# A change to a kernel

A Trainium2 kernel in Tile for eight cores. Each change is traced through the code before it is run; then its result is given, and at the end why.

## The inputs

From the reference program:

~~~python
D_MODEL = 1024
BATCH = 1
SEQ = 512
DEPTH = 1
GRID_W = 64
CTX_LEN = 256
D_MIX = D_MODEL
D_REC = D_MIX // 2
D_ATT = D_MIX - D_REC
HEAD_DIM = 64
N_ATT_HEADS = D_ATT // HEAD_DIM
N_REC_BLOCKS = 8
REC_BLOCK = D_REC // N_REC_BLOCKS
CONV_W = 4
CONV_PAD_LEFT = 2
LRU_C = 8.0
WIN_ROWS = 8
WIN_COLS = 16
D_FF = 2816
N_MOD = 9
RES_W_FFN = 0.5
EPS = 1e-6
NEG_INF = -1e30
C_RG = D_REC
C_Q = 2 * D_REC
C_K = C_Q + D_ATT
C_V = C_K + D_ATT
D_IN = C_V + D_ATT
kernel_name = "hybrid_rglru_natten_macaron_dit_layer"
_drawn_inputs = setup_float32
def setup_float32(seed: int = 0) -> dict:
    key = jax.random.key(0)
    ks = jax.random.split(key, 24)
    nrm = jax.random.normal
    f32 = jnp.float32
    lam_u = jax.random.uniform(ks[20], (DEPTH, 2, D_REC), f32, 0.9, 0.999)
    a0 = lam_u ** (1.0 / LRU_C)
    return {
        "x": nrm(ks[0], (BATCH, SEQ, D_MODEL), f32),
        "c": nrm(ks[1], (BATCH, D_MODEL), f32),
        "ctx": nrm(ks[2], (BATCH, CTX_LEN, D_MODEL), f32),
        "c_ctx": nrm(ks[3], (D_MODEL,), f32),
        "w_mod": nrm(ks[4], (DEPTH, D_MODEL, N_MOD * D_MODEL), f32) * D_MODEL ** -0.5,
        "b_mod": nrm(ks[5], (DEPTH, N_MOD * D_MODEL), f32) * 0.02,
        "norm_pre": 1.0 + 0.05 * nrm(ks[6], (DEPTH, 3, D_MODEL), f32),
        "norm_post": 1.0 + 0.05 * nrm(ks[7], (DEPTH, 3, D_MODEL), f32),
        "ffn1_w_gu": nrm(ks[8], (DEPTH, D_MODEL, 2 * D_FF), f32) * D_MODEL ** -0.5,
        "ffn1_w_down": nrm(ks[9], (DEPTH, D_FF, D_MODEL), f32) * D_FF ** -0.5,
        "ffn2_w_gu": nrm(ks[10], (DEPTH, D_MODEL, 2 * D_FF), f32) * D_MODEL ** -0.5,
        "ffn2_w_down": nrm(ks[11], (DEPTH, D_FF, D_MODEL), f32) * D_FF ** -0.5,
        "w_in": nrm(ks[12], (DEPTH, D_MODEL, D_IN), f32) * D_MODEL ** -0.5,
        "w_out": nrm(ks[13], (DEPTH, D_MIX, D_MODEL), f32) * D_MIX ** -0.5,
        "conv_w": nrm(ks[14], (DEPTH, CONV_W, D_REC), f32) * CONV_W ** -0.5,
        "conv_b": nrm(ks[15], (DEPTH, D_REC), f32) * 0.02,
        "lru_wa": nrm(ks[16], (DEPTH, 2, N_REC_BLOCKS, REC_BLOCK, REC_BLOCK), f32) * REC_BLOCK ** -0.5,
        "lru_ba": nrm(ks[17], (DEPTH, 2, D_REC), f32) * 0.02,
        "lru_wx": nrm(ks[18], (DEPTH, 2, N_REC_BLOCKS, REC_BLOCK, REC_BLOCK), f32) * REC_BLOCK ** -0.5,
        "lru_bx": nrm(ks[19], (DEPTH, 2, D_REC), f32) * 0.02,
        "lru_lambda": jnp.log(a0) - jnp.log1p(-a0),
        "na_rpb": nrm(ks[21], (DEPTH, N_ATT_HEADS, 2 * WIN_ROWS - 1, 2 * WIN_COLS - 1), f32) * 0.1,
    }
def setup_float32(seed=0):
    import zlib
    import numpy as np
    out = dict(_drawn_inputs(seed))
    spreads = {}
    factors = {'conv_b': 3.67, 'lru_ba': 49.223, 'lru_bx': 8.0, 'na_rpb': 50.909}
    for name, (base, spread) in spreads.items():
        noise = np.random.default_rng([zlib.crc32(name.encode()), seed]).standard_normal(out[name].shape)
        drawn = base * np.exp(spread * noise) if base else spread * noise
        out[name] = __import__('jax').numpy.asarray(drawn.astype(out[name].dtype))
    for name, factor in factors.items():
        out[name] = (out[name] * factor).astype(out[name].dtype)
    return out
def setup_inputs():
    return {k: jnp.asarray(v).astype(jnp.bfloat16) for k, v in setup_float32(0).items()}
~~~

## The kernel

This version passes the check below.

~~~python
import numpy as np
import concourse.bass as bass
from concourse import mybir
BF = mybir.dt.bfloat16
F32 = mybir.dt.float32
AF = mybir.ActivationFunctionType
OP = mybir.AluOpType
AX = mybir.AxisListType
GROUPS = [list(range(8))]
ALL = ("core_a", "core_b", "hbm")
DFF = 352
EPS = 1e-6
def input_shard_spec():
    return {
        "x": (None, ALL, None),
        "ctx": (None, ALL, None),
        "ffn1_w_down": (None, ALL, None),
        "ffn2_w_down": (None, ALL, None),
        "conv_w": (None, None, ALL),
        "conv_b": (None, ALL),
        "lru_wa": (None, None, ALL, None, None),
        "lru_wx": (None, None, ALL, None, None),
        "lru_ba": (None, None, ALL),
        "lru_bx": (None, None, ALL),
        "lru_lambda": (None, None, ALL),
        "na_rpb": (None, ALL, None, None),
    }
def _consts():
    import ml_dtypes
    bf = ml_dtypes.bfloat16
    eye = np.eye(128, dtype=bf)
    anti = np.ascontiguousarray(np.eye(128)[::-1]).astype(bf)
    masks = np.zeros((128, 3, 8, 32), np.float32)
    for p in range(128):
        c = 15 - (p % 16)
        for b, lo in enumerate((max(c, 8), c, min(c, 8))):
            m = np.full(32, -1e30, np.float32)
            m[lo : lo + 16] = 0.0
            masks[p, b] = m
    return eye, anti, masks.astype(bf).reshape(128, 768)
def kernel(tc, ins, outs):
    nc = tc.nc
    T, V, S, G, SP = nc.tensor, nc.vector, nc.scalar, nc.gpsimd, nc.sync
    out = outs[0]
    pid = SP.partition_id()
    eye_np, anti_np, masks_np = _consts()
    eye_d = nc.inline_tensor(eye_np, name="eye_const")
    anti_d = nc.inline_tensor(anti_np, name="anti_const")
    mask_d = nc.inline_tensor(masks_np, name="mask_const")
    from contextlib import ExitStack
    es = ExitStack()
    with es:
        ET = mybir.EngineType
        es.enter_context(tc.manual_schedule(engines={ET.PE, ET.Activation, ET.DVE, ET.SP}))
        sb = es.enter_context(tc.sbuf_pool(name="sb", bufs=1))
        wk = es.enter_context(tc.sbuf_pool(name="wk", bufs=2))
        pf = es.enter_context(tc.psum_pool(name="pf", bufs=6))
        pt = es.enter_context(tc.psum_pool(name="pt", bufs=2))
        dr = es.enter_context(tc.tile_pool(name="dr", bufs=1, space=bass.MemoryType.DRAM))
        def st(shape, dt, name, tag=None):
            return sb.tile(shape, dt, name=name, tag=tag or name)
        SYNC = mybir.DependencyInfo(mybir.DependencyClass.Sync, mybir.DependencyReason.DATA)
        def table(name):
            S.preload_act_table_set(name)
        LNEXP = "natural_log_exp_and_others"
        TANH = "exp_and_others"
        SILU = "silu_and_others"
        xo = st([96, 1024], BF, "xo")
        eye = st([128, 128], BF, "eye")
        ct = st([128, 2, 8], BF, "ct")
        SP.dma_start(out=xo[0:64, :], in_=ins["x"][0])
        S.dma_start(out=eye[:], in_=eye_d[:, :])
        S.dma_start(out=xo[64:96, :], in_=ins["ctx"][0])
        S.dma_start(out=ct[:, 0, :], in_=ins["c"].rearrange("o (p k) -> (o p) k", k=8))
        S.dma_start(out=ct[:, 1, :], in_=ins["c_ctx"].rearrange("(p k) -> p k", k=8))
        wm = ins["w_mod"][0].rearrange("(p k) c -> p k c", k=8)
        wm1 = st([128, 8, 256], BF, "wm1")
        SP.dma_start(out=wm1[:], in_=wm[:, :, bass.ds(pid * 256, 256)])
        vec = st([120, 128], BF, "vec")
        SP.dma_start(out=vec[0:72, :], in_=ins["b_mod"].rearrange("o (t p) -> (o t) p", p=128))
        SP.dma_start(out=vec[72:96, :], in_=ins["norm_pre"].rearrange("o i (k p) -> (o i k) p", p=128))
        SP.dma_start(out=vec[96:120, :], in_=ins["norm_post"].rearrange("o i (k p) -> (o i k) p", p=128))
        gu, dn = [], []
        for f in (1, 2):
            gu.append(st([128, 8, 2 * DFF], BF, f"gu{f}"))
            dn.append(st([128, 3, 1024], BF, f"dn{f}"))
        def load_gu(i):
            src = ins[f"ffn{i+1}_w_gu"][0].rearrange("(k p) c -> p k c", p=128)
            return [
                SP.dma_start(
                    out=gu[i][:, k0 : k0 + 4, h * DFF : (h + 1) * DFF],
                    in_=src[:, k0 : k0 + 4, bass.ds(pid * DFF + h * 2816, DFF)],
                )
                for h in range(2)
                for k0 in (0, 4)
            ]
        def load_dn(i):
            src = ins[f"ffn{i+1}_w_down"][0]
            return [
                SP.dma_start(out=dn[i][:, 0:2, :], in_=src[0:256, :].rearrange("(k p) d -> p k d", p=128)),
                SP.dma_start(out=dn[i][0:96, 2, :], in_=src[256:352, :]),
            ]
        gate_loads = load_gu(0)
        ones = st([128, 128], BF, "ones")
        V.memset(ones[:], 1.0 / 1024)
        epst = st([128, 1], F32, "epst")
        V.memset(epst[:], EPS)
        tiny = st([128, 1], F32, "tiny")
        V.memset(tiny[:], 1e-18)
        wm2 = st([128, 8, 1024], BF, "wm2", "wm2")
        win = st([128, 8, 320], BF, "win")
        prm = st([128, 8], BF, "prm")
        wab = st([128, 2, 128], BF, "wab")
        V.memset(wab[:], 0.0)
        anti = st([128, 128], BF, "anti")
        msk = st([128, 3, 256], BF, "msk")
        zz = st([1, 64], BF, "zz")
        V.memset(zz[:], 0.0)
        bias = st([128, 8, 32], BF, "bias")
        wout = st([128, 8, 1024], BF, "wout")
        r1 = dr.tile([1, 512], BF, name="r1")
        r2 = dr.tile([1, 15 * 16 * 32], BF, name="r2")
        r1a, r2a = r1[:], r2[:]
        def load_vectors():
            with nc.allow_non_contiguous_dma(reason="tiny per-channel vectors"):
                for j, nme in enumerate(("lru_ba", "lru_bx", "lru_lambda")):
                    S.dma_start(out=prm[:, j : j + 1], in_=ins[nme].rearrange("o d (c u) -> (o d c) u", u=1))
                for d in range(2):
                    S.dma_start(out=prm[d * 64 : d * 64 + 64, 3:4], in_=ins["conv_b"].rearrange("o (c u) -> (o c) u", u=1))
                S.dma_start(out=prm[0:64, 4:8], in_=ins["conv_w"][0].rearrange("k c -> c k"))
        def load_bias(step):
            if step == 0:
                SP.dma_start(out=r1[0:1, 0:8], in_=zz[0:1, 0:8])
                SP.dma_start(out=r1[0:1, 473:512], in_=zz[0:1, 0:39])
                SP.dma_start(out=r1[0:1, 8:473], in_=ins["na_rpb"].rearrange("o h a b -> o (h a b)"))
            elif step == 1:
                SP.dma_start(
                    out=r2a.rearrange("o (a c j) -> (o a) c j", a=15, c=16),
                    in_=bass.AP(r1a.tensor, r1a.offset, [[31, 15], [1, 16], [1, 32]]),
                )
            else:
                SP.dma_start(out=bias[:], in_=bass.AP(r2a.tensor, r2a.offset, [[32, 128], [512, 8], [1, 32]]))
        def load_mixer():
            load_bias(2)
            SP.dma_start(out=anti[:], in_=anti_d[:, :])
            SP.dma_start(out=msk[:], in_=mask_d[:, :].rearrange("p (b j) -> p b j", b=3))
            for j, nme in enumerate(("lru_wa", "lru_wx")):
                for d in range(2):
                    SP.dma_start(out=wab[d * 64 : d * 64 + 64, j, d * 64 : d * 64 + 64], in_=ins[nme][0, d, 0])
            wi = ins["w_in"][0].rearrange("(k p) c -> p k c", p=128)
            for o, g in enumerate((1, 0, 3, 2, 4)):
                SP.dma_start(out=win[:, :, o * 64 : (o + 1) * 64], in_=wi[:, :, bass.ds(pid * 64 + g * 512, 64)])
        load_bias(0)
        def bck(a, n):
            return a.unsqueeze(2).to_broadcast([128, 8, n])
        def bct(a, n):
            return a.unsqueeze(1).to_broadcast([128, 8, n])
        def sumsq(parts, n):
            ps = pt.tile([128, n], F32, name="prms", tag="ptr")
            k = 0
            for y in parts:
                kk = y.shape[1]
                sq = wk.tile([128, kk, n], BF, name=f"sq{kk}_{n}", bufs=4)
                S.activation(sq[:], y, AF.Square)
                yield
                for j in range(kk):
                    T.matmul(ps[:], lhsT=ones[:], rhs=sq[:, j, :], start=(k == 0), stop=(k == 7))
                    k += 1
            return ps
        def rstd(ps, n):
            l = wk.tile([128, n], F32, name=f"ln{n}", bufs=3)
            S.activation(l[:], ps[:], AF.Ln, bias=epst[:])
            yield
            r = wk.tile([128, n], F32, name=f"rs{n}", bufs=3)
            S.activation(r[:], l[:], AF.Exp, scale=-0.5)
            yield
            return r
        def scaled(parts, g, n):
            z = wk.tile([128, 8, n], F32, name=f"pz{n}", bufs=3)
            k = 0
            for y in parts:
                kk = y.shape[1]
                V.tensor_tensor(z[:, k : k + kk, :], y, g[:, k : k + kk].unsqueeze(2).to_broadcast([128, kk, n]), op=OP.mult)
                k += kk
            return z
        def prenorm(x, n, gs, h):
            gg, sh = gs
            gen = sumsq([x], n)
            next(gen)
            z = scaled([x], gg, n)
            ps = yield from rest(gen)
            yield
            r = yield from rstd(ps, n)
            V.tensor_tensor(z[:], z[:], bct(r[:], n), op=OP.mult)
            yield
            V.tensor_tensor(h, z[:], bck(sh[:], n), op=OP.add)
            yield
        def rest(gen):
            return (yield from gen)
        def postnorm(parts, x, n, g, o):
            gen = sumsq(parts, n)
            for _ in parts:
                next(gen)
            ps = yield from rest(gen)
            yield
            z = scaled(parts, g, n)
            r = yield from rstd(ps, n)
            V.tensor_tensor(z[:], z[:], bct(r[:], n), op=OP.mult)
            yield
            V.tensor_tensor(o, z[:], x, op=OP.add)
            yield
        def run(*tasks):
            todo = [[s, g] for s, g in tasks]
            step = 0
            while todo:
                for t in list(todo):
                    if t[0] <= step:
                        try:
                            next(t[1])
                        except StopIteration:
                            todo.remove(t)
                step += 1
        def mod_tiles(w, n, name):
            ps = pf.tile([128, n, 2], F32, name="pmod", tag="f")
            for t in range(n):
                for k in range(8):
                    T.matmul(ps[:, t, :], lhsT=w[:, k, t * 128 : (t + 1) * 128], rhs=sc[:, :, k],
                             start=(k == 0), stop=(k == 7))
            mine = st([128, 2 * n], F32, name + "m")
            V.tensor_copy(mine[:], ps[:].rearrange("p t v -> p (t v)"))
            return mine
        def mvec(m, v):
            if m < 2:
                return e1[:].rearrange("p r (i v) -> p (r i) v", v=2)[:, m * 8 : m * 8 + 8, v]
            return e2[:].rearrange("p r (i v) -> p (r i) v", v=2)[:, m * 8 - 16 : m * 8 - 8, v]
        def shift_scale(i, v):
            sh = st([128, 8], F32, f"sh{i}{v}")
            V.tensor_tensor(sh[:], mvec(3 * i, v), vecT[:, 24 * i : 24 * i + 8], op=OP.add)
            sl = st([128, 8], F32, f"sl{i}{v}")
            V.tensor_tensor(sl[:], mvec(3 * i + 1, v), vecT[:, 24 * i + 8 : 24 * i + 16], op=OP.add)
            gg = st([128, 8], F32, f"gg{i}{v}")
            V.scalar_tensor_tensor(gg[:], sl[:], 1.0, vecT[:, 72 + 8 * i : 80 + 8 * i], op0=OP.add, op1=OP.mult)
            return gg, sh
        def gate_vec(i, v, rw):
            a = st([128, 8], F32, f"ga{i}{v}")
            V.tensor_tensor(a[:], mvec(3 * i + 2, v), vecT[:, 24 * i + 16 : 24 * i + 24], op=OP.add)
            g = st([128, 8], F32, f"gt{i}{v}")
            V.scalar_tensor_tensor(g[:], a[:], rw, vecT[:, 96 + 8 * i : 104 + 8 * i], op0=OP.mult, op1=OP.mult)
            return g
        def collective(outs_, n):
            return tc.collective(replica_groups=GROUPS, shared_outs=outs_, sems=n)
        def send(cc, i, dst, src, repeat=None, rearrange=None):
            kw = {"repeat": repeat} if repeat else {"rearrange": rearrange}
            inc = cc.remote_dma_broadcast_einops(dst, src, remote_sem=cc.sems[i], **kw)
            cc.wait_inc(cc.sems[i], inc, acquire=[dst])
            return cc.last_trigger.ins
        AGF = "R p f -> S p R f"
        AGK = "R p k t -> S p R k t"
        A2A = "R p S f -> S p R f"
        CH = (("c", slice(64, 96), 1), ("a", slice(0, 32), 0), ("b", slice(32, 64), 0))
        MT = [(0, 128), (128, 128), (256, 96)]
        def half(nm):
            return slice(0, 32) if nm == "a" else slice(32, 64)
        def hdst(nm, h_c, h_l):
            return h_c[:] if nm == "c" else h_l[:, :, :, half(nm)]
        def hview(nm, k, h_c, h_l):
            return h_c[:, :, k, :] if nm == "c" else h_l[:, :, k, half(nm)]
        def gate_up(i, rhs, n, act):
            for m, (o, w) in enumerate(MT):
                ps = pf.tile([128, 2, n], F32, name="pgu", tag="f")
                for h in range(2):
                    for k in range(8):
                        T.matmul(ps[0:w, h, :], lhsT=gu[i][:, k, h * DFF + o : h * DFF + o + w], rhs=rhs(k),
                                 start=(k == 0), stop=(k == 7))
                sg = wk.tile([128, n], BF, name=f"sg{n}")
                S.activation(sg[0:w, :], ps[0:w, 0, :], AF.Silu)
                V.tensor_tensor(act[0:w, m, :], ps[0:w, 1, :], sg[0:w, :], op=OP.mult)
                yield
        def down(i, act, part):
            for f in range(0, 8, 2):
                ps = pf.tile([128, 2, 256], F32, name="pdn", tag="f")
                for j in range(2):
                    for m, (o, w) in enumerate(MT):
                        T.matmul(ps[:, j, :], lhsT=dn[i][0:w, m, (f + j) * 128 : (f + j + 1) * 128],
                                 rhs=act[0:w, m, :], start=(m == 0), stop=(m == 2))
                src = ps[:].rearrange("p j (s t) -> p s j t", s=8)
                if (f // 2) % 2 == 0:
                    V.tensor_copy(part[:, :, f : f + 2, :], src)
                else:
                    S.activation(part[:, :, f : f + 2, :], src, AF.Copy)
                yield
        def down_send(cc, slot, i, act, dst):
            part = wk.tile([128, 8, 8, 32], BF, name="part")
            yield from down(i, act, part)
            send(cc, slot, dst, part[:].rearrange("p s k t -> p s (k t)"), rearrange=A2A)
        def add_parts(rv):
            parts = []
            for q in range(2):
                ps = pf.tile([128, 4, 32], F32, name="prd", tag="f")
                for r in range(8):
                    T.matmul(ps[:].rearrange("p k t -> p (k t)"), lhsT=eye[:], rhs=rv[:, r, q * 128 : q * 128 + 128],
                             start=(r == 0), stop=(r == 7))
                parts.append(ps[:])
            return parts
        table(LNEXP)
        ce = st([128, 16], F32, "ce")
        ctf = ct[:].rearrange("p v k -> p (v k)")
        S.activation(ce[:], ctf, AF.Exp, scale=-1.0)
        V.tensor_scalar(ce[:], ce[:], 1.0, None, op0=OP.add)
        V.reciprocal(ce[:], ce[:])
        sc = st([128, 2, 8], BF, "sc")
        V.tensor_tensor(sc[:].rearrange("p v k -> p (v k)"), ctf, ce[:], op=OP.mult)
        x0 = st([128, 8, 96], F32, "x0")
        e1 = st([128, 8, 4], F32, "mod1e")
        e2 = st([128, 8, 14], F32, "mod2e")
        hc = st([128, 8, 8, 32], BF, "hc")
        hl = st([128, 8, 8, 64], BF, "hl", "hl")
        acts = {nm: st([128, 3, 256], BF, f"act{nm}") for nm in "cab"}
        with collective([e1[:], e2[:], hc[:], hl[:]], 5) as cc:
            for q in range(2):
                px = pt.tile([128, 4, 96], BF, name="ptr")
                for k in range(4):
                    T.transpose(px[:, k, :], xo[:, (4 * q + k) * 128 : (4 * q + k + 1) * 128], eye[0:96, 0:96])
                V.tensor_copy(x0[:, 4 * q : 4 * q + 4, :], px[:])
            m1 = mod_tiles(wm1, 2, "mod1")
            trig = send(cc, 0, e1[:], m1[:], AGF)
            for ld in gate_loads[2:]:
                tc.add_manual_dep(ld.ins, trig.name, SYNC, reason="after the first gather")
            xh = st([128, 8, 96], F32, "xh", "xh")
            hpre = {}
            def first_norm():
                ps = yield from sumsq([x0[:, 0:4, :], x0[:, 4:8, :]], 96)
                r0 = yield from rstd(ps, 96)
                hpre["r"] = r0
            run((0, first_norm()))
            table(SILU)
            load_vectors()
            pv = pt.tile([128, 120], BF, name="ptr")
            T.transpose(pv[:], vec[:], eye[0:120, 0:120])
            vecT = st([128, 120], F32, "vecT")
            V.tensor_copy(vecT[:], pv[:])
            for i, (nm, sl, v) in enumerate(CH):
                V.tensor_tensor(xh[:, :, sl], x0[:, :, sl], bct(hpre["r"][:, sl], 32), op=OP.mult)
                if i != 2:
                    gs0 = shift_scale(0, v)
                t = wk.tile([128, 8, 32], F32, name="pn32")
                V.tensor_tensor(t[:], xh[:, :, sl], bck(gs0[0][:], 32), op=OP.mult)
                h = st([128, 8, 32], BF, f"h0own{nm}")
                V.tensor_tensor(h[:], t[:], bck(gs0[1][:], 32), op=OP.add)
                trig = send(cc, i + 1, hdst(nm, hc, hl), h[:], AGK)
            first = load_dn(0)[0]
            tc.add_manual_dep(first.ins, trig.name, SYNC, reason="after the first gathers")
            load_bias(1)
            SP.dma_start(out=wm2[:, :, 0:896], in_=wm[:, :, bass.ds(pid * 896 + 2048, 896)])
            load_mixer()
            for nm, sl, v in CH[0:2]:
                for _ in gate_up(0, lambda k: hview(nm, k, hc, hl), 256, acts[nm]):
                    pass
            prf = st([128, 8], F32, "prf")
            V.tensor_copy(prf[:, 0:4], prm[:, 0:4])
            V.tensor_copy(prf[0:64, 4:8], prm[0:64, 4:8])
            hb = st([128, 2], F32, "hb")
            V.tensor_scalar(hb[:], prf[:, 0:2], 0.5, None, op0=OP.mult)
            diag = st([64, 4, 128], BF, "diag")
            for j in range(4):
                for d in range(2):
                    V.tensor_scalar(diag[:, j, d * 64 : d * 64 + 64], eye[0:64, 0:64], prf[0:64, 4 + j : 5 + j], None, op0=OP.mult)
            bm = st([128, 3, 4, 8, 16], BF, "bm")
            bsum = st([128, 3, 8, 32], BF, "bsum")
            for b in range(3):
                G.tensor_tensor(bsum[:, b, :, :], bias[:], msk[:, b, :].rearrange("p (r j) -> p r j", j=32), op=OP.add)
            G.memset(bm[:, :, 0:2], -1e30)
            G.memset(bm[:, :, 2:4], 0.0)
            G.tensor_copy(bm[:, 0, 0, :, 0:8], bsum[:, 0, :, 8:16])
            G.tensor_copy(bm[:, 0, 1, :, :], bsum[:, 0, :, 16:32])
            G.tensor_copy(bm[:, 1, 0, :, :], bsum[:, 1, :, 0:16])
            G.tensor_copy(bm[:, 1, 1, :, :], bsum[:, 1, :, 16:32])
            G.tensor_copy(bm[:, 2, 0, :, :], bsum[:, 2, :, 0:16])
            G.tensor_copy(bm[:, 2, 1, :, 8:16], bsum[:, 2, :, 16:24])
            m2 = mod_tiles(wm2, 7, "mod2")
            send(cc, 4, e2[:], m2[:], AGF)
            gub = gate_up(0, lambda k: hview("b", k, hc, hl), 256, acts["b"])
            next(gub)
            gv0 = {v: gate_vec(0, v, 0.5) for v in (1, 0)}
            gs1 = {v: shift_scale(1, v) for v in (1, 0)}
            for _ in gub:
                pass
        h1c = st([128, 8, 8, 32], BF, "h1c", "hc")
        h1l = st([128, 8, 8, 64], BF, "h1l")
        rv = {nm: st([128, 8, 256], BF, f"rv{nm}") for nm in "cab"}
        x1 = {"c": st([128, 8, 32], F32, "x1c")}
        x1l = st([128, 8, 64], F32, "x1l")
        x1["a"], x1["b"] = x1l[:, :, 0:32], x1l[:, :, 32:64]
        x1["c"] = x1["c"][:]
        xpc = st([64, 259], BF, "xpc")
        xpl = st([64, 515], BF, "xpl")
        for t_, n in ((xpc, 256), (xpl, 512)):
            V.memset(t_[:, 0:2], 0.0)
            V.memset(t_[:, n + 2 : n + 3], 0.0)
        gr = st([64, 512], F32, "gr")
        qT = st([64, 4, 8, 16], BF, "qT")
        kc = st([64, 256], BF, "kc")
        kT = st([64, 8, 64], BF, "kT")
        VG = [[(0, 0, 8), (8, 56, 8)], [(0, 8, 16)], [(0, 24, 16)], [(0, 40, 16)]]
        kt = [kT[:].rearrange("p r (g c) -> p r g c", c=8)[:, :, 0::7, :]] + [kT[:, :, 8 + 16 * g : 24 + 16 * g] for g in range(3)]
        vt = [st([64, 8, 16], BF, f"vt{g}") for g in range(4)]
        vtc = st([64, 256], BF, "vtc")
        vl = st([128, 4, 64], BF, "vl")
        vc = st([128, 2, 64], BF, "vc")
        def v_tokens(dst, src):
            pvv = pt.tile([128, 64], BF, name="pvv", tag="ptr")
            T.transpose(pvv[:], src, eye[0:64, 0:64])
            V.tensor_copy(dst, pvv[:])
        def project(nm, psl, o, w):
            for k in range(8):
                T.matmul(psl, lhsT=win[:, k, o : o + w], rhs=hview(nm, k, h1c, h1l), start=(k == 0), stop=(k == 7))
        def nat(ap, c0):
            return ap.rearrange("p (r c) -> p r c", c=64)[:, :, c0 : c0 + 32]
        xl = st([128, 768], BF, "xl")
        ta = st([128, 768], F32, "ta", "xh")
        tx = st([128, 768], F32, "tx")
        av = st([128, 768], F32, "av")
        th = st([128, 768], F32, "th")
        q1 = st([128, 768], F32, "q1")
        uu = st([128, 768], F32, "uu")
        hcs = st([128, 256], F32, "hcs")
        hf = st([128, 256], F32, "hf")
        hs = st([128, 512], BF, "hs")
        SEG = [slice(0, 256), slice(256, 512), slice(512, 768)]
        pj = {}
        def grid(t_, lo):
            return t_[lo : lo + 64, :].rearrange("p (r c) -> p r c", c=32)
        def proj(nm, o, w):
            pj[nm, o] = pf.tile([w, 256], F32, name="pin", tag="f")
            project(nm, pj[nm, o][:], o, w)
            return pj[nm, o]
        def out_v(nm):
            c0 = 0 if nm == "a" else 32
            p2 = grid(pj[nm, 256], 0)
            for g, pieces in enumerate(VG):
                for o, g0, w in pieces:
                    lo, hi = max(g0, c0), min(g0 + w, c0 + 32)
                    if lo < hi:
                        V.tensor_copy(vt[g][:, :, o + lo - g0 : o + hi - g0], p2[:, :, lo - c0 : hi - c0])
        def out_x(nm):
            c0 = 0 if nm == "a" else 32
            V.tensor_copy(nat(xpl[:, 2:514], c0), grid(pj[nm, 0], 64))
        def out_g(nm):
            c0 = 0 if nm == "a" else 32
            S.activation(nat(gr[:], c0), grid(pj[nm, 0], 0), AF.Copy)
            gelu_poly(c0)
        def out_k(nm):
            c0 = 0 if nm == "a" else 32
            V.tensor_copy(kT[:, :, c0 : c0 + 32], grid(pj[nm, 128], 0))
        def out_q(nm):
            c0 = 0 if nm == "a" else 32
            for b in range(2):
                S.activation(qT[:, c0 // 16 + b, :, :], grid(pj[nm, 128], 64)[:, :, 16 * b : 16 * b + 16], AF.Copy, scale=0.125)
        g1 = st([64, 512], F32, "g1")
        def gelu_poly(c0):
            o, i = nat(g1[:], c0), nat(gr[:], c0)
            G.tensor_tensor(o, i, i, op=OP.mult)
            G.tensor_scalar(o, o, 0.044715, 1.0, op0=OP.mult, op1=OP.add)
            G.tensor_tensor(o, o, i, op=OP.mult)
        def conv_mm(src, t0):
            ps = pf.tile([128, 256], F32, name="pcv", tag="f")
            for j in range(4):
                T.matmul(ps[:], lhsT=diag[:, j, :], rhs=src[:, t0 + j : t0 + j + 256], start=(j == 0), stop=(j == 3))
            return ps
        def conv_f(ps, seg):
            V.tensor_scalar(xl[0:64, seg], ps[0:64, :], prf[0:64, 3:4], None, op0=OP.add)
        def conv_b(ps, seg):
            S.activation(xl[64:128, seg], ps[64:128, ::-1], AF.Identity, bias=prf[64:128, 3:4])
        def gate_tanh(tt):
            for j, dst in ((0, ta), (1, tx)):
                ps = pf.tile([128, 256], F32, name="pcv", tag="f")
                T.matmul(ps[:], lhsT=wab[:, j, :], rhs=xl[:, tt], start=True, stop=True)
                S.activation(dst[:, tt], ps[:], AF.Tanh, bias=hb[:, j : j + 1], scale=0.5)
        def gate_decay(tt):
            S.activation(av[:, tt], ta[:, tt], AF.Exp, bias=lam[:, 2:3], scale=lam[:, 2:3])
            S.activation(th[:, tt], ta[:, tt], AF.Tanh, bias=lam[:, 1:2], scale=lam[:, 1:2])
            G.tensor_tensor(q1[:, tt], av[:, tt], av[:, tt], op=OP.mult)
        def gate_q(tt):
            V.scalar_tensor_tensor(q1[:, tt], q1[:, tt], 1.0, th[:, tt], op0=OP.add, op1=OP.mult)
        def gate_u(tt):
            V.scalar_tensor_tensor(uu[:, tt], tx[:, tt], 1.0, xl[:, tt], op0=OP.add, op1=OP.mult)
        def drive_act(tt):
            S.activation(q1[:, tt], q1[:, tt], AF.Ln, bias=tiny[:], scale=0.25)
            S.activation(q1[:, tt], q1[:, tt], AF.Exp, scale=0.5)
        def drive_mul(tt):
            V.tensor_tensor(uu[:, tt], uu[:, tt], q1[:, tt], op=OP.mult)
        GRP = ((0, 1), (1, 2), (2, 3), (3, 0))
        pss, pes, sms = {}, {}, {}
        def score_bias(b):
            kind = (0, 1, 1, 2)[b]
            pss[b] = pf.tile([128, 512], F32, name="pss", tag="f")
            T.matmul(pss[b][:], lhsT=anti[:], rhs=bm[:, kind].rearrange("p i r c -> p (i r c)"), start=True, stop=False)
        def scores(b):
            ps = pss[b]
            qb = qT[:, b, :, :].rearrange("p r c -> p (r c)")
            for i, g in enumerate(GRP[b]):
                T.matmul(ps[:, 128 * i : 128 * i + 128], lhsT=qb, rhs=kt[g], start=False, stop=False)
            T.matmul(ps[:, 256:512], lhsT=qb, rhs=kc[:], start=False, stop=True)
        def row_max(b):
            mx = wk.tile([128, 1], F32, name="mx", bufs=4)
            V.tensor_reduce(mx[:], pss[b][:], axis=AX.X, op=OP.max, negate=True)
            sms[b] = mx
        def expo(b):
            pe = wk.tile([128, 512], BF, name="pe", bufs=4)
            sm = wk.tile([128, 1], F32, name="sm", bufs=4)
            S.activation(pe[:], pss[b][:], AF.Exp, bias=sms[b][:], accum_out=sm[:])
            pes[b] = (pe, sm)
        def normalise(b):
            pe, sm = pes[b]
            V.reciprocal(sm[:], sm[:])
            V.tensor_scalar(pe[:], pe[:], sm[:], None, op0=OP.mult)
        ptts, pos = {}, {}
        def flip(b):
            ptts[b] = pt.tile([128, 4, 128], BF, name="ptr")
            for i in range(4):
                T.transpose(ptts[b][:, i, :], pes[b][0][:, i * 128 : i * 128 + 128], eye[:])
        def flip_out(b):
            pT = wk.tile([128, 4, 128], BF, name="pT")
            V.tensor_copy(pT[:], ptts[b][:])
            ptts[b] = pT
        def values(b):
            vals = [vl[:, GRP[b][0], :], vl[:, GRP[b][1], :], vc[:, 0, :], vc[:, 1, :]]
            po = pf.tile([128, 128], F32, name="po", tag="f")
            for i in range(4):
                T.matmul(po[64:128, :], lhsT=vals[i], rhs=ptts[b][:, i, :], start=(i == 0), stop=(i == 3))
            S.activation(ycat[64:128, :].rearrange("p (r c) -> p r c", c=64)[:, :, 16 * b : 16 * b + 16],
                         po[64:128, :].rearrange("p (r c) -> p r c", c=16), AF.Copy)
        ycat = st([128, 512], BF, "ycat")
        lam = st([128, 4], F32, "lam")
        lt = st([128, 2], F32, "lt")
        def lam_params():
            S.activation(lt[:, 0:1], prf[:, 2:3], AF.Abs)
            S.activation(lt[:, 0:1], lt[:, 0:1], AF.Exp, scale=-1.0)
            S.activation(lt[:, 0:1], lt[:, 0:1], AF.Ln, bias=1.0)
            V.tensor_scalar(lt[:, 1:2], prf[:, 2:3], -1.0, 0.0, op0=OP.mult, op1=OP.max)
            V.tensor_tensor(lam[:, 0:1], lt[:, 0:1], lt[:, 1:2], op=OP.add)
            V.tensor_scalar(lam[:, 1:2], lam[:, 0:1], 4.0, None, op0=OP.mult)
            V.tensor_scalar(lam[:, 2:3], lam[:, 0:1], -4.0, None, op0=OP.mult)
        with collective([t_[:] for t_ in rv.values()] + [h1c[:], h1l[:]], 6) as cc:
            def chain(i, nm, sl, v):
                parts = add_parts(rv[nm])
                yield from postnorm(parts, x0[:, :, sl], 32, gv0[v], x1[nm])
                h = st([128, 8, 32], BF, f"h1own{nm}")
                yield from prenorm(x1[nm], 32, gs1[v], h[:])
                trigs.append(send(cc, 3 + i, hdst(nm, h1c, h1l), h[:], AGK))
            trigs = []
            run(*[(4 * i, down_send(cc, i, 0, acts[nm], rv[nm][:])) for i, (nm, _, _) in enumerate(CH)])
            table(LNEXP)
            lam_params()
            run(*[((0, 2, 5)[i], chain(i, *ch)) for i, ch in enumerate(CH)])
            trig = trigs[-1]
        gv1 = gate_vec(1, 0, 1.0)
        gs2 = shift_scale(2, 0)
        gv2 = gate_vec(2, 0, 0.5)
        first = load_gu(1)[0]
        tc.add_manual_dep(first.ins, trig.name, SYNC, reason="after the second gathers")
        load_dn(1)
        SP.dma_start(out=wout[0:64, :, :], in_=ins["w_out"][0, 0:512, :].rearrange("(k p) d -> p k d", p=64))
        SP.dma_start(out=wout[64:128, :, :], in_=ins["w_out"][0, 512:1024, :].rearrange("(k p) d -> p k d", p=64))
        table(TANH)
        s0, s1, s2 = SEG
        pc = proj("c", 64, 128)
        V.tensor_copy(xpc[:, 2:258], pc[0:64, :])
        S.activation(kc[:], pc[64:128, :], AF.Copy)
        proj("a", 0, 128)
        out_x("a")
        out_g("a")
        proj("a", 128, 128)
        out_q("a")
        out_k("a")
        p_ = conv_mm(xpc, 0)
        conv_f(p_, s0)
        conv_b(p_, s0)
        proj("b", 0, 128)
        out_x("b")
        gate_tanh(s0)
        proj("b", 128, 128)
        out_g("b")
        out_k("b")
        p0 = conv_mm(xpl, 0)
        p1 = conv_mm(xpl, 256)
        conv_f(p0, s1)
        conv_b(p1, s1)
        conv_f(p1, s2)
        conv_b(p0, s2)
        out_q("b")
        pc2 = proj("c", 256, 64)
        S.activation(vtc[:], pc2[:], AF.Copy)
        proj("a", 256, 64)
        gate_tanh(s1)
        out_v("a")
        proj("b", 256, 64)
        gate_tanh(s2)
        for b in range(4):
            score_bias(b)
            scores(b)
        row_max(0)
        gate_decay(s0)
        gate_decay(s1)
        out_v("b")
        row_max(1)
        gate_u(s0)
        gate_q(s0)
        gate_u(s1)
        gate_q(s1)
        gate_decay(s2)
        row_max(2)
        gate_u(s2)
        expo(0)
        gate_q(s2)
        row_max(3)
        expo(1)
        S.activation(g1[:], g1[:], AF.Tanh, scale=0.7978845608028654)
        table(LNEXP)
        for t_ in range(2):
            v_tokens(vc[:, t_, :], vtc[:, t_ * 128 : t_ * 128 + 128])
        for g in range(4):
            v_tokens(vl[:, g, :], vt[g][:].rearrange("p r c -> p (r c)"))
        normalise(0)
        flip(0)
        drive_act(s0)
        drive_act(s1)
        normalise(1)
        flip(1)
        drive_act(s2)
        drive_mul(s0)
        V.tensor_tensor_scan(hcs[:], av[:, s0], uu[:, s0], 0.0, op0=OP.mult, op1=OP.add)
        drive_mul(s1)
        V.tensor_tensor_scan(hf[:], av[:, s1], uu[:, s1], hcs[:, 255:256], op0=OP.mult, op1=OP.add)
        drive_mul(s2)
        V.tensor_tensor_scan(hs[:, 256:512], av[:, s2], uu[:, s2], hf[:, 255:256], op0=OP.mult, op1=OP.add)
        flip_out(0)
        expo(2)
        flip_out(1)
        expo(3)
        values(0)
        S.activation(hs[:, 0:256], hf[:], AF.Copy)
        values(1)
        normalise(2)
        flip(2)
        flip_out(2)
        normalise(3)
        flip(3)
        flip_out(3)
        values(2)
        G.tensor_scalar(g1[:], g1[:], 1.0, 0.5, op0=OP.add, op1=OP.mult)
        G.tensor_tensor(g1[:], g1[:], gr[:], op=OP.mult)
        values(3)
        py = pf.tile([64, 512], F32, name="py", tag="f")
        T.matmul(py[:], lhsT=eye[:, 0:64], rhs=hs[:], start=True, stop=False)
        T.matmul(py[:], lhsT=eye[:, 64:128], rhs=hs[:, ::-1], start=False, stop=True)
        V.tensor_tensor(ycat[0:64, :], g1[:], py[:], op=OP.mult)
        yr = st([128, 8, 64], BF, "yr")
        h2l = st([128, 8, 8, 64], BF, "h2l", "hl")
        rv2 = {nm: st([128, 8, 256], BF, f"rv2{nm}", f"rv{nm}") for nm in "ab"}
        fa = st([64, 8, 1024], BF, "fa", "wm2")
        x2 = st([128, 8, 64], F32, "x2")
        x3 = st([128, 8, 64], BF, "x3")
        with collective([yr[:], h2l[:], fa[:]] + [t_[:] for t_ in rv2.values()], 7) as cc:
            send(cc, 0, yr[:], ycat[:].rearrange("p (s t) -> p s t", s=8), rearrange=A2A)
            pw = [pf.tile([128, 4, 64], F32, name="pwo", tag="f") for _ in range(2)]
            for f in range(8):
                for k in range(8):
                    T.matmul(pw[f // 4][:, f % 4, :], lhsT=wout[:, k, f * 128 : (f + 1) * 128], rhs=yr[:, k, :],
                             start=(k == 0), stop=(k == 7))
            def mid(i, nm):
                sl = half(nm)
                yield from postnorm([p_[:, :, sl] for p_ in pw], x1[nm], 32, gv1, x2[:, :, sl])
                h = st([128, 8, 32], BF, f"h2own{nm}")
                yield from prenorm(x2[:, :, sl], 32, gs2, h[:])
                send(cc, 1 + i, h2l[:, :, :, sl], h[:], AGK)
            run(*[(2 * i, mid(i, nm)) for i, nm in enumerate("ab")])
            table(SILU)
            a2 = {}
            for nm in "ab":
                a2[nm] = st([128, 3, 256], BF, f"act2{nm}", f"act{nm}")
                for _ in gate_up(1, lambda k: h2l[:, :, k, half(nm)], 256, a2[nm]):
                    pass
            fo = st([64, 2, 512], BF, "fo")
            def last(i, nm):
                sl = half(nm)
                yield from postnorm(add_parts(rv2[nm]), x2[:, :, sl], 32, gv2, x3[:, :, sl])
                for q in range(2):
                    pz = pt.tile([64, 4, 128], BF, name="ptr")
                    for k in range(4):
                        T.transpose(pz[sl, k, :], x3[:, 4 * q + k, sl], eye[:])
                    src = pz[sl, :, :].rearrange("p k f -> p (k f)")
                    if q == 0:
                        V.tensor_copy(fo[sl, q, :], src)
                    else:
                        S.activation(fo[sl, q, :], src, AF.Copy)
                yield
                send(cc, 5 + i, fa[sl, :, :], fo[sl, :, :].rearrange("p q f -> p (q f)"), AGF)
                SP.dma_start(out=out[0].rearrange("(r t) d -> t r d", r=8)[sl, :, :], in_=fa[sl, :, :])
                yield
            run(*[(4 * i, down_send(cc, 3 + i, 1, a2[nm], rv2[nm][:])) for i, nm in enumerate("ab")])
            table(LNEXP)
            run(*[(4 * i, last(i, nm)) for i, nm in enumerate("ab")])
~~~

## The check

Each version is built for the chip and then run in the instruction-level simulator with its race detector on. The run must end, and the outputs must be finite and agree with the reference within bounds. A version can fail by a data race, a semaphore race, a deadlock, NaN or inf, wrong values, a read of memory that it has not written, or a refusal by the build. The simulator fills memory that was never written with NaN and refuses most reads of bytes that still belong to an earlier tile. Tile gives a tile its slot at its first write; tiles of one tag take their slots in the order in which the code first writes them, while other ready work may be reordered; a deadlock over slots is found when the kernel is built.

## Change 1, to the kernel above

~~~diff
--- before.py
+++ after.py
@@ -454,8 +454,8 @@
             V.tensor_copy(kT[:, :, c0 : c0 + 32], grid(pj[nm, 128], 0))
         def out_q(nm):
             c0 = 0 if nm == "a" else 32
-            for b in range(2):
-                S.activation(qT[:, c0 // 16 + b, :, :], grid(pj[nm, 128], 64)[:, :, 16 * b : 16 * b + 16], AF.Copy, scale=0.125)
+            S.activation(qT[:, c0 // 16 : c0 // 16 + 2, :, :],
+                         grid(pj[nm, 128], 64).rearrange("p r (b c) -> p b r c", c=16), AF.Copy, scale=0.125)
         g1 = st([64, 512], F32, "g1")
         def gelu_poly(c0):
             o, i = nat(g1[:], c0), nat(gr[:], c0)
@@ -549,10 +549,12 @@
                 yield from prenorm(x1[nm], 32, gs1[v], h[:])
                 trigs.append(send(cc, 3 + i, hdst(nm, h1c, h1l), h[:], AGK))
             trigs = []
-            run(*[(4 * i, down_send(cc, i, 0, acts[nm], rv[nm][:])) for i, (nm, _, _) in enumerate(CH)])
-            table(LNEXP)
+            for i, (nm, _, _) in enumerate(CH):
+                if i == 2:
+                    table(LNEXP)
+                run((0, down_send(cc, i, 0, acts[nm], rv[nm][:])))
+            run(*[((0, 2, 5)[i], chain(i, *ch)) for i, ch in enumerate(CH)])
             lam_params()
-            run(*[((0, 2, 5)[i], chain(i, *ch)) for i, ch in enumerate(CH)])
             trig = trigs[-1]
         gv1 = gate_vec(1, 0, 1.0)
         gs2 = shift_scale(2, 0)
@@ -580,72 +582,72 @@
         out_x("b")
         gate_tanh(s0)
         proj("b", 128, 128)
-        out_g("b")
         out_k("b")
+        out_q("b")
         p0 = conv_mm(xpl, 0)
         p1 = conv_mm(xpl, 256)
+        out_g("b")
+        gate_decay(s0)
         conv_f(p0, s1)
         conv_b(p1, s1)
         conv_f(p1, s2)
         conv_b(p0, s2)
-        out_q("b")
         pc2 = proj("c", 256, 64)
-        S.activation(vtc[:], pc2[:], AF.Copy)
-        proj("a", 256, 64)
         gate_tanh(s1)
-        out_v("a")
-        proj("b", 256, 64)
         gate_tanh(s2)
         for b in range(4):
             score_bias(b)
             scores(b)
-        row_max(0)
-        gate_decay(s0)
-        gate_decay(s1)
-        out_v("b")
-        row_max(1)
         gate_u(s0)
         gate_q(s0)
+        row_max(0)
+        proj("a", 256, 64)
+        proj("b", 256, 64)
+        gate_decay(s1)
         gate_u(s1)
+        row_max(1)
+        gate_decay(s2)
         gate_q(s1)
-        gate_decay(s2)
+        gate_u(s2)
         row_max(2)
-        gate_u(s2)
         expo(0)
+        expo(1)
         gate_q(s2)
         row_max(3)
-        expo(1)
+        V.tensor_copy(vtc[:], pc2[:])
+        out_v("a")
+        out_v("b")
         S.activation(g1[:], g1[:], AF.Tanh, scale=0.7978845608028654)
+        expo(2)
         table(LNEXP)
+        normalise(0)
+        flip(0)
+        normalise(1)
+        flip(1)
         for t_ in range(2):
             v_tokens(vc[:, t_, :], vtc[:, t_ * 128 : t_ * 128 + 128])
         for g in range(4):
             v_tokens(vl[:, g, :], vt[g][:].rearrange("p r c -> p (r c)"))
-        normalise(0)
-        flip(0)
         drive_act(s0)
         drive_act(s1)
-        normalise(1)
-        flip(1)
         drive_act(s2)
+        normalise(2)
+        flip_out(0)
+        flip(2)
         drive_mul(s0)
         V.tensor_tensor_scan(hcs[:], av[:, s0], uu[:, s0], 0.0, op0=OP.mult, op1=OP.add)
+        expo(3)
+        flip_out(1)
+        values(0)
         drive_mul(s1)
         V.tensor_tensor_scan(hf[:], av[:, s1], uu[:, s1], hcs[:, 255:256], op0=OP.mult, op1=OP.add)
+        G.tensor_copy(hs[:, 0:256], hf[:])
+        values(1)
         drive_mul(s2)
-        V.tensor_tensor_scan(hs[:, 256:512], av[:, s2], uu[:, s2], hf[:, 255:256], op0=OP.mult, op1=OP.add)
-        flip_out(0)
-        expo(2)
-        flip_out(1)
-        expo(3)
-        values(0)
-        S.activation(hs[:, 0:256], hf[:], AF.Copy)
-        values(1)
-        normalise(2)
-        flip(2)
-        flip_out(2)
         normalise(3)
         flip(3)
+        V.tensor_tensor_scan(hs[:, 256:512], av[:, s2], uu[:, s2], hf[:, 255:256], op0=OP.mult, op1=OP.add)
+        flip_out(2)
         flip_out(3)
         values(2)
         G.tensor_scalar(g1[:], g1[:], 1.0, 0.5, op0=OP.add, op1=OP.mult)
@@ -698,6 +700,8 @@
                 send(cc, 5 + i, fa[sl, :, :], fo[sl, :, :].rearrange("p q f -> p (q f)"), AGF)
                 SP.dma_start(out=out[0].rearrange("(r t) d -> t r d", r=8)[sl, :, :], in_=fa[sl, :, :])
                 yield
-            run(*[(4 * i, down_send(cc, 3 + i, 1, a2[nm], rv2[nm][:])) for i, nm in enumerate("ab")])
-            table(LNEXP)
+            for i, nm in enumerate("ab"):
+                if i == 1:
+                    table(LNEXP)
+                run((0, down_send(cc, 3 + i, 1, a2[nm], rv2[nm][:])))
             run(*[(4 * i, last(i, nm)) for i, nm in enumerate("ab")])
~~~

### Trace

1. The hunks, in order.
   - `out_q`: two ACT copies into `qT` become one, with the source viewed as `p b r c`.
   - First collective body: the three `down_send` tasks run one after another instead of staggered, `table(LNEXP)` comes before the third, and `lam_params()` moves behind the chains.
   - Mixer: `out_g("b")`, `out_q("b")`, `gate_decay`, the value projections, the `vtc` copy (ACT to DVE), `out_v`, `expo(1)`, `expo(2)` and `expo(3)` move. `flip(0)` and `flip(1)` move ahead of the six `v_tokens` calls. The `hs[:, 0:256]` copy goes from ACT to GpSimd. The pools touched are `pf` (tag "f", 6 slots), `pt` (tag "ptr", 2 slots) and `wk`.
   - Last collective: the two `down_send` tasks run in sequence, with `table(LNEXP)` between them.

2. `out_q`. The destination `qT[:, c0 // 16 : c0 // 16 + 2, :, :]` is [64, 2, 8, 16]. The source `grid(pj[nm, 128], 64)` is [64, 8, 32], and "p r (b c) -> p b r c" makes it [64, 2, 8, 16] with steps 16, 32, 1 in one PSUM bank. Element (b, r, c) reads column 16b + c of row r, as the loop did. For "a" the slice is blocks 0 to 1, for "b" blocks 2 to 3. The output is SBUF bf16 and the engine is ACT, which reads PSUM, so the operand is legal.

3. Sequential `down_send`. `part` has two slots. The third `part` is first written once the send of the first has read it. That send needs only its own eight Copy or tensor_copy writes, issued earlier, so it does not depend on the third. `pdn` tiles are each written and then copied within one trip, four per task, so the 6 slots turn over. `table(LNEXP)` before the third task leaves only `AF.Copy` to run there; the Trainium skill's ScalarE page says copy is in every set.

4. `lam_params` after the chains. It writes `lam`, whose first reader is `gate_decay(s0)`, much later in the code. It reads `prf[:, 2:3]`, written in the first collective. Abs, Exp and Ln run before `table(TANH)`, so the set is still the exp-and-ln one. Closed.

5. Does `gate_decay(s0)` now read anything unwritten? It reads `ta[:, s0]`, written by `gate_tanh(s0)` before `proj("b", 128, 128)`, and `lam`. Its `q1` multiply on GpSimd reads `av[:, s0]` from the Exp just above. `out_g("b")` reads `pj["b", 0]`, written by `proj("b", 0, 128)`; that tile now lives past p0 and p1 but has a reader soon after. `scores(b)` needs `qT`, `kT` and `kc`; all their writers precede it. Closed.

6. The "f" tag around the value projections. The tiles in code order are pc2, the four gate tiles of s1 and s2, pss0 to pss3, then a256 and b256. The gate tiles are drained by Tanh. When b256 is first written, pc2, pss0, pss1, pss2, pss3 and a256 are the six held tiles, so b256 is the seventh. Does it have a way out? `expo(0)` on ACT releases pss0; it needs `row_max(0)`, which needs only pss0. On DVE, `row_max(0)`, `gate_u`, `gate_q` and the `vtc` copy need nothing from b256. With PE stalled at b256, ACT and DVE can still run on to a release. So no cycle is visible here if each engine keeps its own order; it is a stall.

7. The "ptr" tag around `flip` and `v_tokens`. `flip(b)` makes `ptts[b] = pt.tile([128, 4, 128], BF, name="ptr")`, and `v_tokens` makes `pt.tile([128, 64], BF, name="pvv", tag="ptr")`. Are these one tag? `pf` holds 6 banks and `pt` holds 2; the Trainium skill's PSUM page gives 8 banks per partition. A second tag in `pt` would need two more banks, 10 in all, so `pt` has only one tag, "ptr", with two slots.

8. The "ptr" first writes in the new order are flip(0), flip(1), then pvv for vc0, vc1, vl0, vl1, vl2 and vl3, then flip(2) and flip(3). The earlier holders in the chains are all drained by then. So `ptts[0]` takes one slot and `ptts[1]` the other. The only reader of `ptts[0]` is `V.tensor_copy(pT[:], ptts[b][:])` in `flip_out(0)`; the same holds for `ptts[1]` and `flip_out(1)`. The first pvv transpose on PE therefore waits for one of the two `flip_out` copies.

9. Can `flip_out(0)` run? DVE is in `manual_schedule(engines={ET.PE, ET.Activation, ET.DVE, ET.SP})`, so its instructions keep the written order. That order is `normalise(0)`, `normalise(1)`, six copies `V.tensor_copy(dst, pvv[:])`, `normalise(2)`, then `flip_out(0)`. The first of the six copies reads the pvv that PE has not yet been able to write.
   - PE: `T.transpose(pvv[:], src, eye[0:64, 0:64])` waits for a "ptr" slot.
   - The slot waits for `flip_out(0)` or `flip_out(1)` on DVE.
   - Both stand behind `V.tensor_copy(dst, pvv[:])`, which waits for that transpose.
   
   This is a cycle, with no third slot and no other reader that frees one.

10. Does the old order show the same pattern? There, the six `v_tokens` came first, each with its DVE copy immediately after, so two slots turned over; then flip(0) and flip(1) took both slots, and `flip_out(0)` and `flip_out(1)` stood before flip(2) with no "ptr" tile between. The changed order is what puts a "ptr" user between the flips and their drains. Could reordering save it? Pvv cannot be first written before flip(0) and flip(1), since first writes of a tag follow the code. DVE could only escape by hoisting `flip_out(0)` or `flip_out(1)` past the six copies, which the manual order on DVE rules out.

11. Remaining places, briefly. `pe` and `sm` have four buffers for b = 0 to 3. `pT` has two; the third waits for `values(0)`, which precedes it on PE and needs `vl` and `vc`, themselves behind the cycle. `G.tensor_copy(hs[:, 0:256], hf[:])` reads and writes SBUF only, legal on GpSimd; the `hs[:, 256:512]` scan touches other bytes, and `py` reads both after tracked writes. `V.tensor_copy(vtc[:], pc2[:])` precedes the `v_tokens` reads. In the last collective, `part` has two slots for two tasks and the second task uses Copy only. None of these fails.

12. Weighing. Step 6 is a stall with a release still reachable. Step 9 is a closed loop over the two "ptr" slots, present on every schedule that keeps DVE in written order, and it is found when the kernel is built. The remaining doubt is whether the builder would let DVE pass the blocked copies. The forecast is a deadlock over PSUM slots at the first `v_tokens` after `flip(1)`.

Verdict before the run: it deadlocks (chance of passing: 5 in 100).

### Result

The version deadlocked.

~~~text
concourse.bass_interp.DeadlockException: Deadlock detected!
Tile pvv_1137 (needed by I-1138, InstMatmult from kernel.py::412) is waiting for a slot of tag 'ptr' of pool 'pt' (bufs=2); all of that tag's slots are held by ptr_1125, ptr_1132.
If the tiles on a line above must be live at the same time, raise bufs= for their tag or give some of them another tag.
Core 0, ins I-1139, InstTensorCopy from kernel.py::413 deadlocked waiting for instruction I-1138, InstMatmult from kernel.py::412 to complete in instruction I-1139
Core 0, ins I-1141, InstMatmult from kernel.py::412 deadlocked waiting for instruction I-1138, InstMatmult from kernel.py::412 to start in instruction I-1141
Core 0, ins I-1142, InstTensorCopy from kernel.py::413 deadlocked waiting for instruction I-1141, InstMatmult from kernel.py::412 to complete in instruction I-1142
Core 0, ins I-1142, InstTensorCopy from kernel.py::413 deadlocked waiting for instruction I-1139, InstTensorCopy from kernel.py::413 to start in instruction I-1142
Core 0, ins I-1144, InstMatmult from kernel.py::412 deadlocked waiting for instruction I-1141, InstMatmult from kernel.py::412 to start in instruction I-1144
Core 0, ins I-1145, InstTensorCopy from kernel.py::413 deadlocked waiting for instruction I-1142, InstTensorCopy from kernel.py::413 to start in instruction I-1145
Core 0, ins I-1147, InstMatmult from kernel.py::412 deadlocked waiting for instruction I-114
~~~

## Trying a fix

Step 9 found this fault: `pvv_1137`, needed by I-1138, lacks one of the two 'ptr' slots held by `ptr_1125` and `ptr_1132`, while I-1139 on DVE waits for I-1138. The repair must place a drain before the first `v_tokens`; both flip-outs move there.

~~~diff
--- before.py
+++ after.py
@@ -625,4 +625,6 @@
         normalise(1)
         flip(1)
+        flip_out(0)
+        flip_out(1)
         for t_ in range(2):
             v_tokens(vc[:, t_, :], vtc[:, t_ * 128 : t_ * 128 + 128])
@@ -633,10 +635,8 @@
         drive_act(s2)
         normalise(2)
-        flip_out(0)
         flip(2)
         drive_mul(s0)
         V.tensor_tensor_scan(hcs[:], av[:, s0], uu[:, s0], 0.0, op0=OP.mult, op1=OP.add)
         expo(3)
-        flip_out(1)
         values(0)
         drive_mul(s1)
~~~

Both `ptr` tiles now drain on DVE before any `pvv` copy, so the six value transposes can turn over two slots and `flip(2)` and `flip(3)` find them free. The two `pT` buffers are held longer; the third, in `flip_out(2)`, waits only for `values(0)`, which PE reaches before `flip(3)`. The seventh "f" tile, b256, waits for `expo(0)`, which depends on nothing behind it. A fault that the deadlock hid in the later code is the remaining, smaller risk. Chance of passing: 90 in 100.

The patched version passed the check.

The run confirms that the build and simulation now get past the "ptr" slots; the patched version was not run on a chip. The patch cures the cycle. It gives up the late `flip_out(0)` and `flip_out(1)`: the value transposes still wait for a flip's drain, and both drains now stand ahead of the value copies on DVE. "The repair must place a drain before the first `v_tokens`" is too strong: the six calls could also move ahead of `flip(0)`.

## Why change 1 failed

The rule comes from the message, which lists the holders of a tag's slots: no further tile of a full tag may be needed by work that stands, in an engine's kept order, ahead of every read that would free one of its slots. In the first kernel the six calls came before `flip(0)`, each with its copy right behind it, and no "ptr" tile stood between `flip(1)` and the two drains.

On a chip. The build stops while the instructions are being ordered, so no program exists and nothing reaches a chip.

The trace in hindsight. The forecast was right. Step 9 decided it, on the slot count of steps 7 and 8.

Step 11 has one loose phrase: of the third `pT` and `values(0)` it says "which precedes it on PE". In the code `values(0)` does stand before `flip_out(2)`, but not as two pieces of work on PE. The third `pT` is written by `V.tensor_copy(pT[:], ptts[b][:])` in `flip_out(2)` on DVE; on PE, `flip(2)` is printed before `values(0)`. Step 3 miscounts the writes that fill one `part`: `for f in range(0, 8, 2)` makes four, two `V.tensor_copy` and two `AF.Copy`, not eight; its conclusion does not depend on the count.

The doubt of step 12, whether DVE could pass the blocked copies, is settled by the message: I-1142 waits for I-1139 to start. The stall of step 6 over the six "f" slots is not in the message as printed, and the patched version, which passed, keeps those lines.

To carry over. When a reorder on manually scheduled engines moves PSUM tiles, list the first writes of each tag and the engine order of the reads that free them; no further tile of a full tag may be needed by work standing ahead of every read that could free a slot.
